# A change to a kernel

A Trainium2 kernel in Tile. Each change is traced through the code before it is run; then its result is given, and at the end why.

## The inputs

From the reference program:

~~~python
D_MODEL = 1024
BATCH = 1
SEQ = 512
DEPTH = 1
DEC_BATCH = 8
DEC_SEQ = 4
PAST_LEN = 512
PAGE_SIZE = 128
D_MIX = D_MODEL
H_ATT = 4
ATT_DQ = 64
ATT_KDIM = 2 * ATT_DQ
ATT_DV = D_MIX // 2 // H_ATT
H_ML = 4
ML_DH = D_MIX // 2 // H_ML
FFN_DIM = 2816
NUM_BUCKETS = 32
MAX_DISTANCE = 128
Q_BLOCK = 128
MLSTM_CHUNK = 64
EPS = 1e-6
D_IN = H_ATT * (2 * ATT_KDIM + ATT_DV) + 4 * H_ML * ML_DH + 2 * H_ML
kernel_name = 'hymba_diffattn_mlstm_macaron_step'
_drawn_inputs = setup_inputs
def setup_inputs(seed: int = 0) -> dict:
    key = jax.random.key(seed)
    ks = jax.random.split(key, 24)
    n_pages = PAST_LEN // PAGE_SIZE
    n_used = DEC_BATCH * n_pages
    n_phys = n_used + n_used // 4
    def nrm(k, shape, s):
        return jax.random.normal(k, shape, jnp.float32) * s
    x_prompt = nrm(ks[0], (BATCH, SEQ, D_MODEL), 1.0)
    x_sample = nrm(ks[1], (DEC_BATCH, DEC_SEQ, D_MODEL), 1.0)
    cache_k = nrm(ks[2], (DEPTH, n_phys, PAGE_SIZE, H_ATT, ATT_KDIM), 1.0)
    cache_v = nrm(ks[3], (DEPTH, n_phys, PAGE_SIZE, H_ATT, ATT_DV), 1.0)
    state_C = nrm(ks[4], (DEPTH, DEC_BATCH, H_ML, ML_DH, ML_DH), 0.1)
    state_n = nrm(ks[5], (DEPTH, DEC_BATCH, H_ML, ML_DH), 0.1)
    state_m = nrm(ks[6], (DEPTH, DEC_BATCH, H_ML), 1.0)
    page_table = jax.random.permutation(ks[7], n_phys)[:n_used].reshape(DEC_BATCH, n_pages).astype(jnp.int32)
    rel_bias = nrm(ks[8], (NUM_BUCKETS, H_ATT), 0.5)
    norm_gains = 1.0 + nrm(ks[9], (DEPTH, 6, D_MODEL), 0.05)
    ffn_w_gate = nrm(ks[10], (DEPTH, 2, D_MODEL, FFN_DIM), D_MODEL ** -0.5)
    ffn_w_up = nrm(ks[11], (DEPTH, 2, D_MODEL, FFN_DIM), D_MODEL ** -0.5)
    ffn_w_down = nrm(ks[12], (DEPTH, 2, FFN_DIM, D_MODEL), FFN_DIM ** -0.5)
    w_in = nrm(ks[13], (DEPTH, D_MODEL, D_IN), D_MODEL ** -0.5)
    b_i = nrm(ks[14], (DEPTH, 1, H_ML), 0.1)
    b_f = jnp.linspace(3.0, 6.0, H_ML, dtype=jnp.float32)[None, None, :] + nrm(ks[15], (DEPTH, 1, H_ML), 0.1)
    b_gates = jnp.concatenate([b_i, b_f], axis=1)
    lam_q = nrm(ks[16], (DEPTH, 2, ATT_DQ), 0.1)
    lam_k = nrm(ks[17], (DEPTH, 2, ATT_DQ), 0.1)
    attn_norm = 1.0 + nrm(ks[18], (DEPTH, ATT_DV), 0.05)
    mlstm_norm = 1.0 + nrm(ks[19], (DEPTH, ML_DH), 0.05)
    w_out = nrm(ks[20], (DEPTH, D_MIX, D_MODEL), D_MIX ** -0.5)
    return {'x_prompt': x_prompt, 'x_sample': x_sample, 'cache_k': cache_k, 'cache_v': cache_v,
            'state_C': state_C, 'state_n': state_n, 'state_m': state_m, 'page_table': page_table,
            'rel_bias': rel_bias, 'norm_gains': norm_gains, 'ffn_w_gate': ffn_w_gate, 'ffn_w_up': ffn_w_up,
            'ffn_w_down': ffn_w_down, 'w_in': w_in, 'b_gates': b_gates, 'lam_q': lam_q, 'lam_k': lam_k,
            'attn_norm': attn_norm, 'mlstm_norm': mlstm_norm, 'w_out': w_out}
def setup_inputs(seed=0):
    import zlib
    import numpy as np
    out = dict(_drawn_inputs(seed))
    spreads = {}
    factors = {'lam_q': 8.0, 'lam_k': 15.978, 'mlstm_norm': 2.971, 'attn_norm': 3.76}
    for name, (base, spread) in spreads.items():
        noise = np.random.default_rng([zlib.crc32(name.encode()), seed]).standard_normal(out[name].shape)
        drawn = base * np.exp(spread * noise) if base else spread * noise
        out[name] = __import__('jax').numpy.asarray(drawn.astype(out[name].dtype))
    for name, factor in factors.items():
        out[name] = (out[name] * factor).astype(out[name].dtype)
    return out
~~~

## The kernel

This version passes the check below. Parts that the changes do not touch are left out, as marked.

~~~python
import math
from contextlib import ExitStack
import numpy as np
import concourse.bass as bass
import concourse.tile as tile
from concourse import mybir
from concourse.bass import IndirectOffsetOnAxis
F32 = mybir.dt.float32
F32R = mybir.dt.float32r
I32 = mybir.dt.int32
AF = mybir.ActivationFunctionType
ALU = mybir.AluOpType
AX = mybir.AxisListType
PSUM = bass.MemoryType.PSUM
D = 1024
SEQ = 512
NB = 8
NT = 4
NS = NB * NT
T = SEQ + NS
HA = 288
HB = T - HA
BLOCKS = (((0, 128), (128, 128), (256, 32)), ((288, 128), (416, 128)))
PAST = 512
PAGE = 128
NPG = PAST // PAGE
H = 4
DH = 128
DQ = 64
FFN = 2816
KT = D // 128
KF = FFN // 128
LATE = 10
WK = 4
A_STEPS = 5
KEPT = 3
# ... lines 37 to 44 stand in the diff
NEG = -1.0e30
LAM0 = 0.8 - 0.6 * math.exp(-0.3 * 0)
def _bucket(n):
    n = np.maximum(n, 0)
    me = NBK // 2
    ratio = np.maximum(n, me).astype(np.float32) / np.float32(me)
    large = me + (np.log(ratio).astype(np.float32) / np.float32(math.log(MAXD / me))
                  * np.float32(NBK - me)).astype(np.int32)
    return np.where(n < me, n, np.minimum(large, NBK - 1))
class _Pack:
    def __init__(self):
        self.cols = {}
        self.parts = []
        self.w = 0
    def add(self, name, a):
        a = np.asarray(a, np.float32)
        self.cols[name] = (self.w, a.shape[0], a.shape[1])
        self.parts.append((self.w, a))
        self.w += a.shape[1]
    def array(self):
# ... lines 65 to 68 left out
def _constants():
    P = np.arange(128)
    base = _Pack()
    base.add("ident", np.eye(128))
# ... lines 73 to 108 left out
class _Side:
# ... lines 110 to 117 left out
    def add(self, name, gen):
        self.queues[name].append(gen)
    def step(self, *names):
        for name in names or self.queues:
            q, act = self.queues[name], self.active[name]
            while q and len(act) < self.width[name]:
                act.append(q.pop(0))
# ... lines 125 to 133 left out
def _take(gen, n):
    for _ in range(n):
# ... lines 136 to 139 left out
class _Builder:
    def __init__(self, tc, ins, outs, ctx):
# ... lines 142 to 146 left out
        self.cb, self.cm, self.cs = _constants()
    def cols(self, half):
        return slice(0, HA) if half == 0 else slice(HA, T)
    def hw(self, half):
        return HA if half == 0 else HB
    def load_raw(self, src, cols):
        nk = src.shape[1]
        t = self.raw.tile([128, 8, 256], F32, name="raw")
        self.nc.sync.dma_start(out=t[:, 0:nk, 0:cols], in_=src)
        return t
    def split(self, raw, nk, c0, pool=None):
        nc = self.nc
        w = []
        for k0 in range(0, nk, WK):
# ... lines 161 to 163 left out
            nc.scalar.copy(out=wh[:, 0:n], in_=s)
# ... lines 165 to 169 left out
    def mm3(self, ps, w, xh, xl, k0, first, last):
        nc = self.nc
        for k, (wh, wl) in enumerate(w):
            st = first and k == 0
            sp = last and k0 + k == last - 1
# ... lines 175 to 183 left out
    def smp_tile(self, half):
        return self.smp.tile([128, 512], F32, name="smp")[:, 0:self.hw(half)]
    def ps_tile(self):
        return self.aux.tile([128, 512], F32, name="aux")
    def table(self):
        self.tc.keep_in_program_order(self.nc.scalar.preload_act_table_set("natural_log_exp_and_others"))
    def rstd_act(self, src, dim, out):
        nc = self.nc
        n = out.shape[0]
        nc.scalar.activation(out=out, in_=src, func=AF.Ln, scale=1.0 / dim, bias=self.eps[0:n, 0:1])
        nc.scalar.activation(out=out, in_=out, func=AF.Exp, scale=-0.5)
    def rstd(self, ss, n, out):
        ps = self.ps_tile()
        self.nc.tensor.matmul(ps[:, 0:n], lhsT=self.ones, rhs=ss, start=True, stop=True)
        self.rstd_act(ps[:, 0:n], D, out)
    def h_tiles(self, half):
        n = self.hw(half)
        return [self.h8.tile([128, KT, HA], F32R, name="h8")[:, :, 0:n] for _ in range(2)]
# ... lines 202 to 229 left out
    def post_evac(self, ps, m, half, gi, first, hold=False):
# ... lines 231 to 267 left out
    def ffn_first(self, li, between=None):
        raws = [self.raw.tile([128, 8, 256], F32, name="raw") for _ in range(2)]
        for sub in range(2):
            cs = slice(sub * 128, sub * 128 + 128)
            for t, w in zip(raws, self.ffn_views(li)):
                self.nc.sync.dma_start(out=t[:, :, cs], in_=w[:, :, cs])
# ... lines 274 to 276 left out
    def ffn_weights(self, li, first=None, skip=0):
        wg, wu, _ = self.ffn_views(li)
        for mc in range(KF // 2):
            cs = slice(mc * 256, mc * 256 + 256)
            if mc == 0:
                rg, ru = first or self.ffn_first(li)
            else:
                rg, ru = self.load_raw(wg[:, :, cs], 256), self.load_raw(wu[:, :, cs], 256)
# ... lines 285 to 290 left out
    def u_tiles(self, li, ctx):
        up = ctx.enter_context(self.tc.tile_pool(name="u%d" % li, bufs=1))
        fp = ctx.enter_context(self.tc.tile_pool(name="ft%d" % li, bufs=2))
        return up.tile([128, KF, T], F32R, name="uh%d" % li), self.u_rows(up, li, 0, KF - LATE), fp
    def u_rows(self, pool, li, m0, m1):
        t = pool.tile([128, m1 - m0, T], F32R, name="ul%d_%d" % (li, m0))
        return [t[:, m, :] for m in range(m1 - m0)]
    def ffn(self, li, hs, ws, gpost, finish, before=None, u=None, lead=None, done=None):
# ... lines 299 to 301 left out
        def weight():
            return ready.pop(0) if ready else next(gen)
        with ExitStack() as ctx:
            uh, ul, fp = u or self.u_tiles(li, ctx)
            sgs = {}
            def gate_out(pg, m, half, early=False):
                n = self.hw(half)
                sg = fp.tile([128, HA], F32, name="sg", bufs=3)[:, 0:n]
                nc.vector.tensor_tensor(out=sg, in0=pg, in1=self.rs(hs, half), op=ALU.mult)
# ... lines 311 to 319 left out
            def upper_out(pu, m, half):
                sl = self.cols(half)
                sg = sgs.pop((m, half))
# ... lines 323 to 325 left out
                nc.scalar.copy(out=uh[:, m, sl], in_=uu)
                nc.vector.tensor_tensor(out=ul[m][:, sl], in0=uu, in1=uh[:, m, sl].bitcast(F32), op=ALU.subtract)
            def gate(m, half, w):
                pg = self.acc_tile(half)
                _run(self.mmh(pg, w, hs, half))
                gate_out(pg, m, half)
# ... lines 332 to 335 left out
            w = [weight() for _ in range(3)]
            pg, pu, pn = done or (self.acc_tile(0), self.smp_tile(0), self.smp_tile(0))
            if not lead:
                first = [self.mmh(p, x, hs, 0) for p, x in zip((pg, pu, pn), w)]
# ... lines 340 to 346 left out
            for k in range(KT):
                if k == (6 if lead else 1):
                    self.rs(hs, 0)
                    gate_out(pg, 0, 0, True)
# ... lines 351 to 372 left out
            self.post_tiles(self.h8, "h8")
            groups = [(k0, min(WK, KF - k0)) for k0 in range(0, KF, WK)]
            def tiles(m):
                cs = slice(m * 128, m * 128 + 128)
                ra = self.raw.tile([128, 16, 128], F32, name="raw")
                nc.sync.dma_start(out=ra, in_=wd[:, 0:16, cs])
                rb = self.raw.tile([128, 16, 128], F32, name="raw")
                nc.sync.dma_start(out=rb[:, 0:6, :], in_=wd[:, 16:22, cs])
# ... lines 381 to 403 left out
    def next_h(self, gi, weights, take):
        hs = [None, None]
        ws = (weights, [])
        def steps():
# ... lines 408 to 410 left out
            ws[1].append(next(weights))
            with self.tc.issue_after(self.last_evac):
                ws[1].extend(next(weights) for _ in range(take - 1))
# ... lines 414 to 419 left out
    def memory(self):
        nc, tc, ec = self.nc, self.tc, self.ctx.enter_context
        self.per = ec(tc.tile_pool(name="per", bufs=1))
        self.h8 = ec(tc.tile_pool(name="h8", bufs=4))
# ... lines 424 to 428 left out
        self.aux = ec(tc.tile_pool(name="auxp", bufs=3, space=PSUM))
        self.smp = ec(tc.tile_pool(name="smpp", bufs=2, space=PSUM))
        per = self.per
        self.X = per.tile([128, KT, T], F32, name="X")
        self.base = per.tile([128, self.cb.w], F32, name="base")
        self.ident = self.base[:, 0:128]
# ... lines 435 to 439 left out
    def setup(self):
# ... lines 441 to 452 left out
        for kk in range(2):
            cs = slice(kk * 512, kk * 512 + 512)
            for b, (t0, n) in enumerate(BLOCKS[0]):
                nc.sync.dma_start(out=xt[0:n, b, cs], in_=xp[t0:t0 + n, cs])
        def second():
            for b, (t0, n) in enumerate(BLOCKS[1]):
                n0 = min(t0 + n, SEQ) - t0
# ... lines 460 to 463 left out
        nc.tensor.transpose(gp[:, 0:48], gt, self.ident[0:48, 0:48])
# ... lines 465 to 470 left out
        def turn(half, k):
            c0 = half * HA
            ps = self.acc_tile(0) if half == 0 and k in (3, 4) else self.ps_tile()
            for b, (t0, n) in enumerate(BLOCKS[half]):
                nc.tensor.transpose(ps[:, t0 - c0:t0 - c0 + n], xt[0:n, 3 * half + b, k * 128:k * 128 + 128],
                                    self.ident[0:n, 0:n])
# ... lines 477 to 481 left out
        def copy(half, k, f):
            f(out=self.X[:, k, self.cols(half)], in_=xps.pop((half, k)))
# ... lines 484 to 486 left out
        ps = self.acc_tile(0), self.smp_tile(0), self.smp_tile(0)
# ... lines 488 to 492 left out
        jobs = {"t": turn, "h": parts, "w": split, "m": step, "s": sums,
                "a": lambda *a: copy(*a, nc.scalar.copy), "d": lambda *a: copy(*a, nc.vector.tensor_copy)}
# ... lines 495 to 503 left out
    def bias_windows(self, space):
        nc = self.nc
        o, r, w = self.cs.cols["oh"]
# ... lines 507 to 510 left out
        ps = self.ps_tile()
# ... lines 512 to 517 left out
    def mix_consts(self, mp, gk):
# ... lines 519 to 522 left out
        w = self.cs.cols["oh"][0]
# ... lines 524 to 531 left out
        pt = gk.tile([128, NB * NPG], I32, name="pt")
        pf = i["page_table"].rearrange("b n -> (b n)")
        nc.gpsimd.dma_start(out=pt, in_=bass.AP(tensor=pf.tensor, offset=pf.offset, ap=[[0, 128], [1, NB * NPG]]))
# ... lines 535 to 538 left out
        def scv(name):
            o, r, w = self.cs.cols[name]
# ... lines 541 to 558 left out
        ps = self.ps_tile()
# ... lines 560 to 566 left out
        ptf = gk.tile([128, NB * NPG], F32, name="ptf")
        nc.vector.tensor_copy(out=ptf, in_=pt)
        nc.vector.tensor_scalar(out=ptf, in0=ptf, scalar1=float(PAGE), scalar2=mcv("pcol"), op0=ALU.mult, op1=ALU.add)
        self.idx = mp.tile([128, NB * NPG], I32, name="idx")
# ... lines 571 to 578 left out
    def gate_weights(self):
# ... lines 580 to 584 left out
        for k0 in range(0, KT, WK):
            wh = self.wt.tile([128, WK, 128], F32R, name="wh")
            nc.gpsimd.memset(wh.bitcast(F32), 0.0)
            for a in range(2):
                s = raw[:, k0:k0 + WK, a * 4:a * 4 + 4]
                d, e = (slice(b, b + 4) for b in (a * 32, 64 + a * 32))
                nc.scalar.copy(out=wh[:, :, d], in_=s)
# ... lines 592 to 604 left out
    def gates(self, mp, gk, ig, lf):
# ... lines 606 to 614 left out
        e = gk.tile([H, T], F32, name="e")
# ... lines 616 to 620 left out
        m = gk.tile([H, T], F32, name="m")
# ... lines 622 to 624 left out
        S = slice(SEQ, T)
        nc.vector.tensor_tensor_scan(b[:, S], self.scv("rstm"), lf[:, S], 0.0, ALU.mult, ALU.add)
        nc.vector.tensor_tensor_scan(m[:, 0:SEQ], lf[:, 0:SEQ], ig[:, 0:SEQ], 0.0, ALU.add, ALU.max)
# ... lines 628 to 637 left out
        nc.gpsimd.dma_start(out=self.o["m_prompt"].rearrange("l o h -> h (l o)"), in_=m[:, SEQ - 1:SEQ])
# ... lines 639 to 641 left out
        row_r = gk.tile([H, T], F32, name="row_r")
        w = gk.tile([H, T], F32, name="row_w")
        nc.vector.tensor_tensor(out=row_r, in0=b, in1=m, op=ALU.subtract)
        nc.vector.tensor_copy(out=w[:, 0:128], in_=row_r[:, 0:128])
        nc.vector.tensor_tensor(out=w[:, 128:512].rearrange("h (c t) -> h c t", c=3),
                                in0=row_r[:, 128:512].rearrange("h (c t) -> h c t", c=3),
                                in1=m[:, 0:384].rearrange("h (c t) -> h c t", c=3)[:, :, 127:128].to_broadcast([H, 3, 128]),
                                op=ALU.add)
        nc.vector.tensor_tensor(out=w[:, S].rearrange("h (b t) -> h b t", b=NB),
                                in0=row_r[:, S].rearrange("h (b t) -> h b t", b=NB),
                                in1=m0.unsqueeze(2).to_broadcast([H, NB, NT]), op=ALU.add)
        nc.scalar.activation(out=w, in_=w, func=AF.Exp)
        ce = gk.tile([36, T], F32, name="ce")
        nc.vector.memset(ce, 0.0)
        nc.vector.tensor_tensor(out=ce[0:4], in0=ig, in1=b, op=ALU.subtract)
        nc.scalar.activation(out=ce[32:36], in_=m, func=AF.Exp, scale=-1.0)
        self.rw = mp.tile([36, 2, SEQ], F32R, name="rw")
        nc.gpsimd.memset(self.rw.bitcast(F32), 0.0)
        for a, row in enumerate((row_r, w)):
            nc.scalar.copy(out=self.rw[0:4, a, :], in_=row[:, 0:SEQ])
            nc.vector.tensor_tensor(out=self.rw[32:36, a, :], in0=row[:, 0:SEQ], in1=self.rw[0:4, a, :].bitcast(F32),
# ... lines 663 to 670 stand in the diff
            nc.tensor.transpose(ps[0:n, c * 36:c * 36 + 36], ce[:, c * 128:c * 128 + n], self.ident[0:36, 0:36])
        pv = ps[:, 0:144].rearrange("p (c x) -> p c x", c=4)
        self.ccol = mp.tile([128, 4, H], F32, name="ccol")
        nc.vector.tensor_copy(out=self.ccol, in_=pv[:, :, 0:H])
        self.ecol = mp.tile([128, 4, H], F32, name="ecol")
        nc.vector.tensor_copy(out=self.ecol, in_=pv[:, :, 32:32 + H])
        cs = gk.tile([NS, H], F32, name="ccols")
        nc.vector.tensor_copy(out=cs, in_=ps[0:NS, 144:144 + H])
        ex = gk.tile([H, 3, H, NS], F32, name="ex")
        dl = self.scv("delta").rearrange("a (h t) -> a h t", h=H)
        es = gk.tile([H, NS], F32, name="es")
        nc.scalar.activation(out=es, in_=m[:, S], func=AF.Exp, scale=-1.0)
        for a, row in enumerate((row_r[:, S], w[:, S], es)):
            nc.vector.tensor_tensor(out=ex[:, a], in0=dl, in1=row.unsqueeze(1).to_broadcast([H, H, NS]), op=ALU.mult)
        yield
        ps = self.ps_tile()
        nc.tensor.matmul(ps[:, 0:256], lhsT=ones[0:H, :], rhs=ex[:, 0:2].rearrange("a b h t -> a (b h t)"), start=True, stop=True)
        nc.tensor.matmul(ps[:, 256:257], lhsT=ex[:, 2].rearrange("a h t -> a (h t)"), rhs=ones[0:H, 0:1], start=True, stop=True)
        self.sw = mp.tile([128, H, NS], F32, name="sw")
        nc.vector.tensor_copy(out=self.sw, in_=ps[:, 128:256].rearrange("p (h t) -> p h t", h=H))
# ... lines 691 to 693 left out
        nc.vector.tensor_tensor(out=ds, in0=ps[0:NS, 0:128].rearrange("p (h t) -> p h t", h=H),
                                in1=cs.unsqueeze(2).to_broadcast([NS, H, NS]), op=ALU.add)
# ... lines 696 to 704 left out
        ps = self.ps_tile()
        nc.tensor.transpose(ps[:, 0:NS], nst, self.ident[0:NS, 0:NS])
# ... lines 707 to 711 left out
    def proj_half(self, w, hs, dst, half, scale):
        ps = self.acc_tile(half)
        _run(self.mmh(ps, w, hs, half))
        self.proj_out(ps, hs, dst, half, scale)
    def proj_out(self, ps, hs, dst, half, scale):
        nc = self.nc
        r = self.rs(hs, half)
        d = dst[:, self.cols(half)]
# ... lines 720 to 722 left out
    def proj_to(self, w, hs, dst, scale):
        for half in range(2):
            self.proj_half(w, hs, dst, half, scale)
            yield
    def tok_major(self, src, dst):
        nc = self.nc
        ps = self.ps_tile()
        for b in range(4):
            nc.tensor.transpose(ps[:, b * 128:b * 128 + 128], src[:, b * 128:b * 128 + 128], self.ident)
        nc.scalar.copy(out=dst, in_=ps.rearrange("p (b d) -> p b d", b=4))
    def head_out(self, y, rows, which):
        nc = self.nc
        ps = self.ps_tile()
        nc.tensor.transpose(ps[:, 0:128], y, self.ident)
        nc.vector.tensor_scalar(out=rows, in0=ps[:, 0:128], scalar1=self.hg[:, which:which + 1], scalar2=None, op0=ALU.mult)
    def attn_head(self, h, k, v, side):
        nc = self.nc
        hd = self.hd
        kt = hd.tile([128, 4, 128], F32, name="kt")
        vt = hd.tile([128, 4, 132], F32, name="vt")
        for qb in range(4):
            side.add("attn", self.attn_block(h, qb, self.X[:, 4 + h, :], k, vt))
        self.tok_major(v, vt[:, :, 0:128])
        nc.gpsimd.dma_start(out=self.o["v_prompt"][0, 0].rearrange("(b p) h d -> p b h d", p=128)[:, :, h, :],
                            in_=vt[:, :, 0:128])
# ... lines 748 to 755 stand in the diff
        return bass.AP(tensor=a.tensor, offset=a.offset, ap=[a.ap[0], [4 * H * 32, 2], [H * 32 + 8, 4], [1, NT]])
    def attn_block(self, h, qb, q, k, vt):
        nc = self.nc
        wk = self.wk
        n = (qb + 1) * 128
        P = []
        z = wk.tile([128, 6], F32, name="z", bufs=6)
        for c in range(2):
# ... lines 764 to 770 stand in the diff
                nc.vector.tensor_tensor_reduce(L[:, 0:f], ps[:, 0:f], strip[:, 0:1].to_broadcast([128, f]), 1.0, -3.0e38,
                                               ALU.add, ALU.max, z[:, 4 + c:5 + c])
            nc.vector.tensor_tensor_reduce(L[:, f:n], ps[:, f:n], strip[:, 256 - n + f:256], 1.0,
                                           z[:, 4 + c:5 + c] if f else -3.0e38, ALU.add, ALU.max, z[:, c:c + 1])
            nc.vector.tensor_scalar_mul(z[:, c:c + 1], z[:, c:c + 1], -1.0)
            nc.scalar.activation(out=L[:, 0:n], in_=L[:, 0:n], func=AF.Exp, bias=z[:, c:c + 1],
                                 accum_out=z[:, 2 + c:3 + c])
            P.append(L)
        nc.vector.reciprocal(out=z[:, 2:4], in_=z[:, 2:4])
        nc.vector.tensor_tensor(out=z[:, 3:4], in0=z[:, 3:4], in1=self.nlam, op=ALU.mult)
        nc.vector.tensor_scalar(out=P[1][:, 0:n], in0=P[1][:, 0:n], scalar1=z[:, 3:4], scalar2=None, op0=ALU.mult)
        nc.vector.scalar_tensor_tensor(out=P[0][:, 0:n], in0=P[0][:, 0:n], scalar=z[:, 2:3], in1=P[1][:, 0:n],
                                       op0=ALU.mult, op1=ALU.add)
        yield
        yield
        ps = self.ps_tile()
        for kb in range(qb + 1):
            nc.tensor.transpose(ps[:, kb * 128:kb * 128 + 128], P[0][:, kb * 128:kb * 128 + 128], self.ident)
        aT = wk.tile([128, 512], F32, name="aT", bufs=2)
        nc.scalar.copy(out=aT[:, 0:n], in_=ps[:, 0:n])
        yield
        po = self.ps_tile()
        for kb in range(qb + 1):
            nc.tensor.matmul(po[:, 0:128], lhsT=aT[:, kb * 128:kb * 128 + 128], rhs=vt[:, kb, 0:128],
                             start=kb == 0, stop=kb == qb)
        y = wk.tile([128, 128], F32, name="y", bufs=3)
        nc.scalar.activation(out=y, in_=po[:, 0:128], func=AF.Square, accum_out=z[:, 4:5])
        self.rstd_act(z[:, 4:5], DH, z[:, 4:5])
        nc.vector.tensor_scalar(out=y, in0=po[:, 0:128], scalar1=z[:, 4:5], scalar2=None, op0=ALU.mult)
        yield
        self.head_out(y, self.X[:, h, qb * 128:qb * 128 + 128], 0)
    def attn_samples(self):
        nc = self.nc
# ... lines 804 to 846 stand in the diff
                    yield
                for src, dst, name in ((self.vas, vtok, "v_sample"), (self.kas, None, "k_sample")):
                    ps = self.smp.tile([128, 512], F32, name="smp")
# ... lines 850 to 856 stand in the diff
            Ls = self.pg.tile([128, PAST + NS], F32, name="Ls", bufs=1)
            z = wk.tile([128, 6], F32, name="z", bufs=6)
            f = PAST - 128
            nc.vector.tensor_tensor_reduce(Ls[:, 0:f], lg[:, 0:f], self.sbias[:, 0:1].to_broadcast([128, f]), 1.0, -3.0e38,
                                           ALU.add, ALU.max, z[:, 3:4])
            nc.vector.tensor_tensor_reduce(Ls[:, f:PAST], lg[:, f:PAST], self.sbias[:, 0:128], 1.0, z[:, 3:4], ALU.add, ALU.max, z[:, 0:1])
            ln = self.smp.tile([128, 512], F32, name="smp")
            for j in range(4):
                for h in range(H):
                    nc.tensor.matmul(ln[32 * h:32 * h + 32, 0:NS], lhsT=self.qz[:, 4 * g + j, h, :], rhs=self.kas[:, h, :],
                                     start=j == 0, stop=j == 3, tile_position=(0, 32 * h))
            nc.vector.tensor_tensor_reduce(Ls[:, PAST:PAST + NS], ln[:, 0:NS], self.sbnew[:, g, :], 1.0, z[:, 0:1],
                                           ALU.add, ALU.max, z[:, 1:2])
            nc.vector.tensor_scalar_mul(z[:, 1:2], z[:, 1:2], -1.0)
            nc.scalar.activation(out=Ls, in_=Ls, func=AF.Exp, bias=z[:, 1:2], accum_out=z[:, 2:3])
            nc.vector.reciprocal(out=z[:, 2:3], in_=z[:, 2:3])
            nc.vector.tensor_tensor(out=z[:, 2:3], in0=z[:, 2:3], in1=self.lamsel, op=ALU.mult)
            s2 = self.pg.tile([128, 128], F32, name="s2", bufs=1)
            nc.vector.tensor_scalar(out=s2, in0=self.mcv("sel2"), scalar1=z[:, 2:3], scalar2=None, op0=ALU.mult)
            yield
            ps = self.smp.tile([128, 512], F32, name="smp")
            for pg in range(NPG):
                nc.tensor.matmul(ps[:, pg * 128:pg * 128 + 128], lhsT=Ls[:, pg * 128:pg * 128 + 128], rhs=s2,
                                 start=True, stop=True)
            aT = self.pg.tile([128, 512], F32, name="saT", bufs=1)
            nc.scalar.copy(out=aT, in_=ps)
            ps2 = self.smp.tile([128, 512], F32, name="smp")
            nc.tensor.matmul(ps2[0:NS, 0:128], lhsT=Ls[:, PAST:PAST + NS], rhs=s2, start=True, stop=True)
            an = self.pg.tile([NS, 128], F32, name="san", bufs=1)
            nc.scalar.copy(out=an, in_=ps2[0:NS, 0:128])
            yield
            po = self.smp.tile([128, 512], F32, name="smp")
            for j in range(4):
                sj = slice(32 * j, 32 * j + 32)
                nc.tensor.matmul(po[sj, :], lhsT=an[:, sj], rhs=vtok, start=True, stop=False, tile_position=(0, 32 * j))
            for pg in range(NPG):
                for j in range(4):
                    sj = slice(32 * j, 32 * j + 32)
                    nc.tensor.matmul(po[sj, :], lhsT=aT[:, pg * 128 + 32 * j:pg * 128 + 32 * j + 32], rhs=vps[j],
                                     start=False, stop=pg == NPG - 1, tile_position=(0, 32 * j))
                if pg < NPG - 1:
                    vps = [page(1, 4 * g + j, pg + 1) for j in range(4)]
                yield
                yield
            y = wk.tile([128, 128], F32, name="y", bufs=3)
# ... lines 902 to 905 left out
            y2 = wk.tile([128, 128], F32, name="y", bufs=3)
# ... lines 907 to 910 left out
            ps = self.smp.tile([128, 512], F32, name="smp")
            nc.tensor.transpose(ps[:, 0:128], y, self.ident)
            src = ps[:, 0:128].rearrange("p (j x) -> p j x", j=4)[:, :, 0:16].rearrange("p j (h t) -> p h j t", h=H)
            dst = self.X[:, 0:H, SEQ + 16 * g:SEQ + 16 * g + 16].rearrange("p h (j t) -> p h j t", j=4)
            nc.vector.tensor_scalar(out=dst, in0=src, scalar1=self.hg[:, 0:1], scalar2=None, op0=ALU.mult)
            yield
    def ml_norm(self, num, den, e, n, z):
        nc = self.nc
        nc.scalar.activation(out=z[:, 0:1], in_=den, func=AF.Abs)
        nc.vector.tensor_tensor(out=z[:, 0:1], in0=z[:, 0:1], in1=e, op=ALU.max)
        nc.vector.reciprocal(out=z[:, 0:1], in_=z[:, 0:1])
        y = self.wk.tile([128, 128], F32, name="y", bufs=3)
        nc.scalar.activation(out=y, in_=num, func=AF.Square, scale=z[:, 0:1], accum_out=z[:, 1:2])
        self.rstd_act(z[:, 1:2], DH, z[:, 1:2])
        nc.vector.tensor_scalar(out=y, in0=num, scalar1=z[:, 0:1], scalar2=z[:, 1:2], op0=ALU.mult, op1=ALU.mult)
        return y
    def ml_head(self, h, q, k, v):
        nc = self.nc
        hd, wk = self.hd, self.wk
        kt = hd.tile([128, 4, 128], F32, name="kt")
        vt = hd.tile([128, 4, 132], F32, name="vt")
# ... lines 932 to 938 stand in the diff
            nc.scalar.activation(out=E[:, c, :], in_=E[:, c, :], func=AF.Exp, bias=self.ccol[:, c, h:h + 1])
        self.tok_major(k, kt)
# ... lines 941 to 947 stand in the diff
        self.tok_major(v, vt[:, :, 0:128])
        yield
        ps = self.ps_tile()
        for c in range(4):
            s = slice(c * 128, c * 128 + 128)
            nc.tensor.matmul(ps[:, s], lhsT=k[:, s], rhs=q[:, s], start=True, stop=True)
        for c in range(4):
            nc.vector.tensor_scalar(out=kt[:, c, :], in0=kt[:, c, :], scalar1=E[:, c, 127:128], scalar2=None, op0=ALU.mult)
        pt = E
        nc.vector.tensor_tensor(out=pt, in0=ps.rearrange("p (c t) -> p c t", c=4), in1=E, op=ALU.mult)
        yield
        C = None
        last = None
        for c in range(4):
            s = slice(c * 128, c * 128 + 128)
            kv = self.ps_tile()
            nc.tensor.matmul(kv[:, 0:130], lhsT=kt[:, c, :], rhs=vt[:, c, 0:130], start=True, stop=True)
            Cn = wk.tile([128, 132], F32, name="C")
            if c == 0:
                nc.vector.tensor_copy(out=Cn[:, 0:130], in_=kv[:, 0:130])
            else:
                nc.vector.scalar_tensor_tensor(out=Cn[:, 0:130], in0=C[:, 0:130], scalar=fw[:, c:c + 1], in1=kv[:, 0:130],
# ... lines 970 to 972 left out
            if c:
                nc.tensor.matmul(num[:, 0:130], lhsT=qw[:, s], rhs=C[:, 0:130], start=False, stop=True)
            z = wk.tile([128, 6], F32, name="z", bufs=6)
            y = self.ml_norm(num[:, 0:128], num[:, 128:129], self.ecol[:, c, h:h + 1], 128, z)
            if last:
                self.head_out(*last)
            last = (y, self.X[:, 4 + h, s], 1)
            C = Cn
            yield
        self.head_out(*last)
        nc.gpsimd.dma_start(out=self.o["C_prompt"][0, 0, h], in_=C[:, 0:128])
        nc.vector.tensor_copy(out=self.nnew[:, NS + h:NS + h + 1], in_=C[:, 128:129])
        if h == H - 1:
            ps = self.ps_tile()
            nc.tensor.transpose(ps[0:H, 0:128], self.nnew[:, NS:NS + H], self.ident)
            nst = wk.tile([128, 128], F32, name="y", bufs=3)[0:H, :]
            nc.vector.tensor_copy(out=nst, in_=ps[0:H, 0:128])
            nc.gpsimd.dma_start(out=self.o["n_prompt"][0, 0], in_=nst)
    def ml_state(self):
        nc = self.nc
# ... lines 993 to 999 stand in the diff
                yield C
    def ml_sample_head(self, h):
        nc = self.nc
        wk = self.wk
        maskb = self.mcv("maskb")
        oC = self.o["C_sample"][0]
        ahead = [next(self.states), next(self.states)]
        ps = self.ps_tile()
        for a in range(2):
            nc.tensor.transpose(ps[0:NS, a * 128:a * 128 + 128], self.sm[:, 1 + a, h, :], self.ident)
        nc.tensor.matmul(ps[0:NS, 256:256 + NS], lhsT=self.sm[:, 1, h, :], rhs=self.sm[:, 0, h, :], start=True, stop=True)
        ks = wk.tile([NS, 128], F32, name="ks", bufs=1)
        nc.vector.tensor_scalar(out=ks, in0=ps[0:NS, 0:128], scalar1=self.wss[:, h:h + 1], scalar2=None, op0=ALU.mult)
        vs = wk.tile([NS, 132], F32, name="vs", bufs=1)
        nc.vector.memset(vs[:, 128:130], 1.0)
        nc.vector.tensor_copy(out=vs[:, 0:128], in_=ps[0:NS, 128:256])
        b0, b1, b2 = (slice(a * NS, a * NS + NS) for a in range(3))
        kr = wk.tile([3 * NS, 128], F32R, name="kr", bufs=1)
        for b in (b0, b2):
            nc.scalar.copy(out=kr[b], in_=ks)
        nc.vector.tensor_tensor(out=kr[b1], in0=ks, in1=kr[b0].bitcast(F32), op=ALU.subtract)
        vr = wk.tile([3 * NS, 128], F32R, name="vr", bufs=1)
        for b in (b0, b1):
            nc.scalar.copy(out=vr[b], in_=vs[:, 0:128])
        nc.vector.tensor_tensor(out=vr[b2], in0=vs[:, 0:128], in1=vr[b0].bitcast(F32), op=ALU.subtract)
        p = wk.tile([NS, NS], F32, name="ps")
# ... lines 1026 to 1028 left out
        nc.vector.tensor_tensor(out=bass.AP(tensor=a.tensor, offset=a.offset, ap=[a.ap[0], [NS + NT, NB], [1, NT]]),
                                in0=self.sm[:, 0, h, :].rearrange("p (b t) -> p b t", b=NB), in1=w, op=ALU.mult)
# ... lines 1031 to 1033 left out
        for q2 in range(2):
            C = ahead[q2]
            for bb in range(4):
                b = 4 * q2 + bb
                nc.tensor.matmul(ns[0:NS, 0:130], lhsT=self.qwm[:, b, :], rhs=C[:, bb, 0:130], start=False, stop=b == NB - 1)
        nc.scalar.copy(out=self.nsb[32 * h:32 * h + 32, 0:130], in_=ns[0:NS, 0:130])
        yield
        for q2 in range(2):
            C = ahead[q2]
            vb = self.pg.tile([3 * NS, 4, 128], F32R, name="vb", bufs=1)
# ... lines 1044 to 1048 left out
            for bb in range(4):
                b = 4 * q2 + bb
                nc.vector.scalar_tensor_tensor(out=C[:, bb, 0:128], in0=C[:, bb, 0:128], scalar=w[:, b, NT - 1:NT],
                                               in1=kv[:, bb * 128:bb * 128 + 128], op0=ALU.mult, op1=ALU.add)
            nc.gpsimd.dma_start(out=oC[4 * q2:4 * q2 + 4, h].rearrange("b d e -> d b e"), in_=C[:, :, 0:128])
        ps = self.ps_tile()
# ... lines 1055 to 1059 left out
    def ml_sample_end(self):
        nc = self.nc
        z = self.wk.tile([128, 6], F32, name="z", bufs=6)
        y = self.ml_norm(self.nsb[:, 0:128], self.nsb[:, 128:129], self.ecs, 128, z)
        yield
        ps = self.ps_tile()
        nc.tensor.transpose(ps[:, 0:128], y, self.ident)
        nc.vector.tensor_scalar(out=self.X[:, H:2 * H, SEQ:T], in0=ps[:, 0:128].rearrange("p (h t) -> p h t", h=H),
                                scalar1=self.hg[:, 1:2], scalar2=None, op0=ALU.mult)
        nc.tensor.transpose(ps[0:NS, 128:256], self.nnew[:, 0:NS], self.ident)
        nst = self.wk.tile([128, 128], F32, name="y", bufs=3)[0:NS, :]
# ... lines 1071 to 1074 left out
        ps = self.acc_tile(half)
# ... lines 1076 to 1090 left out
    def mix(self, hs, ws, gpost, finish, before):
        nc, tc = self.nc, self.tc
        gen, ready = ws
        def weight():
            return ready.pop(0) if ready else next(gen)
        xd = tc.dram_tile([128, KT, T], F32, name="x_keep")
# ... lines 1097 to 1104 left out
        side.queue("smp", 1)
        with ExitStack() as ctx:
            ec = ctx.enter_context
            mp = self.mp = ec(tc.tile_pool(name="mixp", bufs=1))
            hdp = tc.tile_pool(name="hd", bufs=2, side="right")
            self.hd = hdp.__enter__()
            gkp = tc.tile_pool(name="gk", bufs=1)
            def project(*jobs):
                for dst, scale in jobs:
                    yield from self.proj_to(weight(), hs, dst, scale)
            def tile_of(name):
                return self.hd.tile([128, T], F32, name=name)
            def run(g, steps=1, marks=()):
                for _ in g:
                    with ExitStack() as after:
                        for ins in marks:
                            after.enter_context(tc.issue_after(ins))
                        for _ in range(steps):
# ... lines 1123 to 1125 left out
            with gkp as gk:
                side.add("prep", self.mix_consts(mp, gk))
                side.step()
                ig = gk.tile([H, T], F32, name="ig")
                lf = gk.tile([H, T], F32, name="lf")
                k, v = tile_of("k"), tile_of("v")
                w = [weight() for _ in range(3)]
                def gate_rows(ps, half):
                    r, sl = self.rs(hs, half), self.cols(half)
                    low = self.tmp.tile([128, HA], F32, name="sqe")[0:36, 0:self.hw(half)]
                    nc.scalar.copy(out=low, in_=ps[64:100])
# ... lines 1137 to 1139 left out
                for half in range(2):
# ... lines 1141 to 1155 left out
                    for p, dst, scale in ((ps[1], aq[0], asc), (ps[2], k, None)):
                        mark = self.proj_out(p, hs, dst, half, scale)
                side.add("prep", self.gates(mp, gk, ig, lf))
                side.add("prep", self.bias_new(mp))
                run(project((v, None), *((aq[h], asc) for h in range(1, 1 + NQ))), GSTEP, (self.last_mm, mark.ins))
                side.drain()
            self.wk = ec(tc.tile_pool(name="wk", bufs=2))
            self.pg = ec(tc.tile_pool(name="pg", bufs=2))
            self.qz = mp.tile([128, NB, H, 32], F32, name="qz")
            nc.gpsimd.memset(self.qz, 0.0)
            self.kas = mp.tile([128, H, NS], F32, name="kas")
            self.vas = mp.tile([128, H, NS], F32, name="vas")
            self.sm = mp.tile([128, 3, H, NS], F32, name="sm")
            self.qwm = mp.tile([128, NB, NS], F32, name="qwm")
            nc.gpsimd.memset(self.qwm, 0.0)
            self.nsb = mp.tile([128, 132], F32, name="nsb")
            self.nnew = mp.tile([128, NS + H], F32, name="nnew")
            self.states = self.ml_state()
            self.new_keys = 0
            side.add("prep", self.attn_head(0, k, v, side))
            run(project(*((aq[h], asc) for h in range(1 + NQ, H))))
            for h in range(H):
                for c in range(2):
                    nc.gpsimd.tensor_copy(
                        out=self.qz_diag(c, h),
                        in_=aq[h][c * 64:c * 64 + 64, SEQ:T].rearrange("p (g j t) -> p g j t", g=2, j=4))
            side.add("smp", self.attn_samples())
            for h in range(1, H):
                k, v = tile_of("k"), tile_of("v")
                run(project((k, None), (v, None)))
                side.add("prep", self.attn_head(h, k, v, side))
            for h in range(H):
                qkv = [tile_of(n) for n in "qkv"]
# ... lines 1189 to 1195 stand in the diff
            ogs = mp.tile([128, H, NS], F32, name="ogs")
            for h in range(H):
                w = weight()
                og.append(tile_of("qkvq"[h]))
                for half in range(2):
                    self.out_gate(w, hs, half, og[h])
                    side.step()
                    for _ in range(MLX):
                        side.step("ml")
                nc.gpsimd.tensor_copy(out=ogs[:, h, :], in_=og[h][:, SEQ:T])
            for q in ("ml", "prep", "attn"):
                side.drain_queue(q)
            def gated(c0, c1):
                for h in range(H):
                    y = self.X[:, H + h, c0:c1]
                    nc.vector.tensor_tensor(out=y, in0=y, in1=og[h][:, c0:c1], op=ALU.mult)
            gated(0, HA)
            gated(HA, SEQ)
            hdp.__exit__(None, None, None)
            yp = tc.tile_pool(name="y8", bufs=2, side="right")
# ... lines 1216 to 1218 left out
            def mixed(half):
                a, b = self.h_tiles(half)
                for k in range(KT):
                    y = self.X[:, k, self.cols(half)]
                    nc.scalar.copy(out=a[:, k, :], in_=y)
                    nc.vector.tensor_tensor(out=b[:, k, :], in0=y, in1=a[:, k, :].bitcast(F32), op=ALU.subtract)
                ms.append((a, b, None))
            def tiles(last, pool):
                for m in range(last):
# ... lines 1228 to 1231 left out
            ws = [next(gen) for _ in range(KEPT)]
# ... lines 1233 to 1239 left out
            for i in range(KT):
                mat(i, *ws[max(0, i + KEPT - KT)], 0)
                if i < KT - KEPT:
                    ws.pop(0)
                    ws.append(next(gen))
                side.step()
            side.drain()
            y = self.X[:, H:2 * H, SEQ:T]
            nc.vector.tensor_tensor(out=y, in0=y, in1=ogs, op=ALU.mult)
            mixed(1)
        with tc.tile_pool(name="wt2", bufs=(KT - KEPT) * KT // WK) as pool:
# ... lines 1251 to 1261 left out
    def final(self):
# ... lines 1263 to 1265 left out
        xt = [self.h8.tile([128, 2, D], F32, name="h8") for _ in range(2)]
# ... lines 1267 to 1269 left out
        def plain(t0, n, x, kk):
            ps = self.ps_tile()
            for k in range(4):
                nc.tensor.transpose(ps[0:n, k * 128:k * 128 + 128], self.X[:, kk * 4 + k, t0:t0 + n], self.ident)
            nc.scalar.copy(out=x[:, kk * 512:kk * 512 + 512], in_=ps[0:n, :])
# ... lines 1275 to 1280 left out
        def turn(half, i, kk, ks):
            t0, n, _ = blocks[half][i]
            c0 = t0 - half * HA
            if (half, i, kk) not in tps:
                tps[half, i, kk] = self.ps_tile() if half and i else self.smp.tile([128, 512], F32, name="smp")
            for k in ks:
                nc.tensor.transpose(tps[half, i, kk][0:n, k * 128:k * 128 + 128],
                                    self.yt[half][:, kk * 4 + k, c0:c0 + n], self.ident)
        def out(half, i, kk, r, dma):
            t0, n, x = blocks[half][i]
            xv = x[:, kk * 512:kk * 512 + 512]
            nc.vector.scalar_tensor_tensor(out=xv, in0=tps.pop((half, i, kk))[0:n, :], scalar=r, in1=xv,
                                           op0=ALU.mult, op1=ALU.add)
            n0 = min(t0 + n, SEQ) - t0
            cs = slice(kk * 512, kk * 512 + 512)
            if n0 < n:
                nc.scalar.dma_start(out=ys[:, cs], in_=xv[n0:n])
            dma.dma_start(out=yp[t0:t0 + n0, cs], in_=xv[0:n0])
        def sums(half, i, ss, out, start, stop):
            t0, n, _ = blocks[half][i]
# ... lines 1301 to 1317 left out
        ps = self.acc.tile([128, 512], F32, name="acc")
# ... lines 1319 to 1344 left out
_OUTS = [('y_prompt', (1, SEQ, D)), ('y_sample', (NB, NT, D)),
         ('k_prompt', (1, 1, SEQ, H, 128)), ('v_prompt', (1, 1, SEQ, H, 128)),
# ... lines 1347 to 1367 left out
~~~

## The check

Each version is built for the chip and then run in the instruction-level simulator with its race detector on. The run must end, and the outputs must be finite and agree with the reference within bounds. A version can fail by a data race, a semaphore race, a deadlock, NaN or inf, wrong values, a read of memory that it has not written, or a refusal by the build. The simulator fills memory that was never written with NaN and refuses most reads of bytes that still belong to an earlier tile. Tile gives a tile its slot at its first write; tiles of one tag take their slots in the order in which the code first writes them, while other ready work may be reordered; a deadlock over slots is found when the kernel is built. The race detector takes semaphore waits and drains, with what follows from them, as order. Queue order serves between TensorE's matmuls and transposes, except in the row-tile case below; on another engine it does not order a compute instruction's write after an earlier compute instruction's read, whatever the distance. It also counts as data races, when nothing orders them, two engines on one PSUM bank and 32-partition quadrant, reads included; two matmuls from different row tiles of one tiling mode into one bank and quadrant; and two Pool instructions in which different Q7 cores both read or both write the same 16 partitions, the cores being counted from each operand's start partition. A wait on an engine's compute instruction covers its earlier compute instructions. Most reads of SBUF or PSUM bytes last written under another tensor's name are refused, padding included.

## Change 1, to the kernel above

~~~diff
--- before.py
+++ after.py
@@ -37,8 +37,9 @@
 TAIL = 3
 SETUP = "t00 t01 t02 t03 t04 h00 h01 a00 h02 a01 t05 h03 a02 t06 t07 w00 m04 h04 w04 w10 d03 h05 a05 m14 h06 w14 d04 a06 h07 a07 t10 t11 m04 t12 m14 w20 w24 h10 d10 m21 t13 h11 d11 m21 t14 h12 d12 m21 t15 h13 d13 m21 t16 h14 d14 m21 t17 h15 d15 m21 h16 d16 m21 h17 d17 m21 s01"
 MLX = 1
-NQ = 3
-GSTEP = 1
+NQ = 2
+GSTEP = 2
+AHEAD = 3
 NBK = 32
 MAXD = 128
 EPS = 1e-6
@@ -663,8 +664,8 @@
                                     op=ALU.subtract)
         self.sel36 = mp.tile([36, H, 128], F32R, name="sel36")
         nc.vector.tensor_copy(out=self.sel36, in_=self.scv("sel36").rearrange("p (h x) -> p h x", h=H))
-        yield
-        yield
+        for _ in range(6):
+            yield
         ps = self.ps_tile()
         for c in range(5):
             n = 128 if c < 4 else NS
@@ -748,8 +749,8 @@
         yield
         self.tok_major(k, kt)
         nc.gpsimd.dma_start(out=self.o["k_prompt"][0, 0].rearrange("(b p) h d -> p b h d", p=128)[:, :, h, :], in_=kt)
-        nc.gpsimd.tensor_copy(out=self.kas[:, h, :], in_=k[:, SEQ:T])
-        nc.gpsimd.tensor_copy(out=self.vas[:, h, :], in_=v[:, SEQ:T])
+        nc.vector.tensor_copy(out=self.kas[:, h, :], in_=k[:, SEQ:T])
+        nc.vector.tensor_copy(out=self.vas[:, h, :], in_=v[:, SEQ:T])
         self.new_keys += 1
     def qz_diag(self, c, h):
         a = self.qz[c * 64:c * 64 + 64, 0, h, 4 * c:4 * c + 4]
@@ -764,7 +765,7 @@
             ps = self.ps_tile()
             nc.tensor.matmul(ps[:, 0:n], lhsT=q[c * 64:c * 64 + 64, qb * 128:qb * 128 + 128],
                              rhs=k[c * 64:c * 64 + 64, 0:n], start=True, stop=True)
-            L = wk.tile([128, 512], F32, name="L", bufs=4)
+            L = wk.tile([128, 512], F32, name="L", bufs=5)
             f = max(n - 256, 0)
             strip = self.strip[:, h, :]
             if f:
@@ -804,43 +805,39 @@
         wk = self.wk
         caches = [self.i[n][0].rearrange("n p h d -> (n p) (h d)") for n in ("cache_k", "cache_v")]
         def page(which, b, pg):
-            if which:
-                t = self.pg.tile([128, 512], F32, name="pgv", bufs=4)
-            else:
-                t = self.pg.tile([128, 512], F32, name="pgin", bufs=3)
+            t = self.pg.tile([128, 512], F32, name="pgin", bufs=7)
             nc.gpsimd.indirect_dma_start(out=t[:, 0:512], out_offset=None, in_=caches[which],
                                          in_offset=IndirectOffsetOnAxis(ap=self.idx[:, b * NPG + pg:b * NPG + pg + 1], axis=0))
             return t[:, 0:512]
         vtok = self.mp.tile([NS, H, 128], F32, name="vas_tok")
-        todo = [(g, pg, j) for g in range(2) for pg in range(NPG) for j in range(4)]
-        ahead = [page(0, 4 * g + j, pg) for g, pg, j in todo[:2]]
+        todo = [(g, 2 * p + e, j) for g in range(2) for p in range(NPG // 2) for j in range(4) for e in range(2)]
+        ahead = [page(0, 4 * g + j, pg) for g, pg, j in todo[:AHEAD]]
         dm = self.mcv("dmask")
         for g in range(2):
             lg = self.smp.tile([128, 512], F32, name="smp")
             last = None
-            def scores(pg, j, kT):
+            def scores(p, j, kT):
                 for h in range(H):
-                    nc.tensor.matmul(lg[32 * h:32 * h + 32, pg * 128:pg * 128 + 128], lhsT=self.qz[:, 4 * g + j, h, :],
-                                     rhs=kT[:, h * 128:h * 128 + 128], start=j == 0, stop=j == 3,
-                                     tile_position=(0, 32 * h))
-            for pg in range(NPG):
+                    nc.tensor.matmul(lg[32 * h:32 * h + 32, p * 256:p * 256 + 256], lhsT=self.qz[:, 4 * g + j, h, :],
+                                     rhs=kT[:, h, :], start=j == 0, stop=j == 3, tile_position=(0, 32 * h))
+            for p in range(NPG // 2):
                 for j in range(4):
-                    kp = ahead.pop(0)
-                    i = todo.index((g, pg, j)) + 2
-                    if i < len(todo):
-                        ahead.append(page(0, 4 * todo[i][0] + todo[i][2], todo[i][1]))
-                    ps = self.smp.tile([128, 512], F32, name="smp")
-                    for h in range(H):
-                        nc.tensor.transpose(ps[:, h * 128:h * 128 + 128], kp[:, h * 128:h * 128 + 128], self.ident)
-                    kT = self.pg.tile([128, 512], F32, name="pgT", bufs=2)
-                    nc.scalar.copy(out=kT, in_=ps)
+                    kT = self.pg.tile([128, H, 256], F32, name="pgT", bufs=2)
+                    for e in range(2):
+                        kp = ahead.pop(0)
+                        i = todo.index((g, 2 * p + e, j)) + AHEAD
+                        if i < len(todo):
+                            ahead.append(page(0, 4 * todo[i][0] + todo[i][2], todo[i][1]))
+                        ps = self.smp.tile([128, 512], F32, name="smp")
+                        for h in range(H):
+                            nc.tensor.transpose(ps[:, h * 128:h * 128 + 128], kp[:, h * 128:h * 128 + 128], self.ident)
+                        nc.scalar.copy(out=kT[:, :, e * 128:e * 128 + 128], in_=ps.rearrange("p (h k) -> p h k", h=H))
                     if last:
                         scores(*last)
-                    last = (pg, j, kT)
-                    if j % 2:
-                        yield
-                if pg == NPG - 2:
-                    vps = [page(1, 4 * g + jj, 0) for jj in range(4)]
+                    last = (p, j, kT)
+                    if p == 1 and j == 1:
+                        vps = [page(1, 4 * g + jj, 0) for jj in range(4)]
+                    yield
             scores(*last)
             if g == 0:
                 while self.new_keys < H:
@@ -850,7 +847,7 @@
                     for h in range(H):
                         nc.tensor.transpose(ps[0:NS, h * 128:h * 128 + 128], src[:, h, :], self.ident)
                     if dst is None:
-                        dst = self.pg.tile([128, 512], F32, name="pgT", bufs=2)[0:NS, :].rearrange("p (h d) -> p h d", h=H)
+                        dst = self.pg.tile([128, H, 256], F32, name="pgT", bufs=2)[0:NS, :, 0:128]
                     nc.scalar.copy(out=dst, in_=ps[0:NS, :].rearrange("p (h d) -> p h d", h=H))
                     nc.gpsimd.dma_start(out=self.o[name][0].rearrange("b t h d -> (b t) h d"), in_=dst)
                     yield
@@ -932,7 +929,7 @@
         nc.vector.memset(vt[:, :, 128:130], 1.0)
         br = self.ps_tile()
         nc.tensor.matmul(br, lhsT=self.sel36[:, h, :], rhs=self.rw[:, 0, :], start=True, stop=True)
-        E = wk.tile([128, 4, 128], F32, name="E", bufs=2)
+        E = wk.tile([128, 512], F32, name="L", bufs=5).rearrange("p (c t) -> p c t", c=4)
         nc.vector.tensor_tensor(out=E, in0=br.rearrange("p (c t) -> p c t", c=4),
                                 in1=self.mcv("tri").unsqueeze(1).to_broadcast([128, 4, 128]), op=ALU.add)
         for c in range(4):
@@ -941,7 +938,7 @@
         yield
         bw = self.ps_tile()
         nc.tensor.matmul(bw, lhsT=self.sel36[:, h, :], rhs=self.rw[:, 1, :], start=True, stop=True)
-        qw = wk.tile([128, 512], F32, name="E", bufs=2)
+        qw = wk.tile([128, 512], F32, name="L", bufs=5)
         nc.vector.tensor_tensor(out=qw[:, 128:512], in0=q[:, 128:512], in1=bw[:, 128:512], op=ALU.mult)
         fw = wk.tile([128, 4], F32, name="fw")
         nc.vector.tensor_copy(out=fw, in_=bw.rearrange("p (c t) -> p c t", c=4)[:, :, 127])
@@ -993,7 +990,7 @@
         sC = self.i["state_C"][0]
         for h in range(H):
             for q2 in range(2):
-                C = self.pg.tile([128, 4, 132], F32, name="cs", bufs=3)
+                C = self.pg.tile([128, 4, 132], F32, name="cs", bufs=2)
                 nc.gpsimd.dma_start(out=C[:, :, 0:128], in_=sC[4 * q2:4 * q2 + 4, h].rearrange("b d e -> d b e"))
                 nc.gpsimd.tensor_copy(out=C[:, :, 128:130],
                                       in_=self.ncol[:, 16 * q2:16 * q2 + 16].rearrange("p (b h) -> p b h", h=H)[:, :, h:h + 1].to_broadcast([128, 4, 2]))
@@ -1189,7 +1186,7 @@
                 run(project(*zip(qkv, (None, msc, None))))
                 side.add("ml", self.ml_head(h, *qkv))
                 for a, src in enumerate(qkv):
-                    nc.gpsimd.tensor_copy(out=self.sm[:, a, h, :], in_=src[:, SEQ:T])
+                    nc.vector.tensor_copy(out=self.sm[:, a, h, :], in_=src[:, SEQ:T])
                 side.add("mls", self.ml_sample_head(h))
             side.add("mls", self.ml_sample_end())
             og = []
~~~

### Trace

1. The hunks, in order.
 - Constants: NQ 3→2, GSTEP 1→2, AHEAD=3.
 - `gates`: two yields become six.
 - `attn_head`: the copies to `kas`/`vas` move from Pool to Vector.
 - `attn_block`: tag `L` goes from 4 to 5 slots.
 - `attn_samples`: `pgv`(4)+`pgin`(3) become `pgin`(7). `pgT` becomes [128,4,256]. Scores run over 256 columns per page pair, in `smp` PSUM.
 - `k_sample` staging takes the new `pgT` shape.
 - `ml_head`: E and qw move from tag `E`(2) to tag `L`.
 - `ml_state`: `cs` 3→2.
 - `mix`: `sm` copies move to Vector.

2. NQ. Weights leave `weight()` as gates, q0, k, v, q1, q2, and then q3 through `range(1 + NQ, H)` = range(3,4), which used to be empty. The order in the stream is unchanged. Could q3 be read before it is projected? `attn_head(0)` is queued before q3, but its blocks read `self.X[:, 4 + h, :]` with h=0. The `qz_diag` loop over all h follows the `run(project(...))`. Closed. The attention output rows written meanwhile are X[:, 0], not X[:, 7].

3. GSTEP and the yields. `run(project((v, None), ...), GSTEP, ...)` makes 3 projections × 2 halves = 6 trips, two steps each. Could `gates` be unfinished when `gk` closes? `side.drain()` stands inside `with gkp`, so the remaining yields are used up there. The six yields sit between writes to `ce`, `rw`, `sel36` and `ps = self.ps_tile()`; among the printed lines no PSUM tile is taken before them and used after them. `ce` and `row_r` are one-slot tiles, and live on. Closed.

4. Copies moved to Vector. `kas`, `vas` and `sm` are SBUF fp32 [128,32] slices and the sources are SBUF tiles, which is legal for Vector. Who waits? The matmul on `self.kas[:, h, :]` and the transposes of `src[:, h, :]` are tracked by Tile through the tiles. `self.new_keys += 1` still follows both copies in trace order, so `while self.new_keys < H` admits the readers after all four heads. Closed.

5. Page order. `todo` for g=0 starts (0,0,0),(0,1,0),(0,0,1),(0,1,1): page e=0, e=1 for each j. The consumer pops at (g, 2p+e, j) in the same nesting g,p,j,e, and appends entry i+3.
 - First trip: pops entry 0, loads entry 3.
 - Middle, g=0 p=1 j=3 e=1: entry 15, loads entry 18 = (1,0,1).
 - Last: entry 31, 34 ≥ 32, no load. Three prefetched, 29 appended, 32 popped. Every page meets its own index.

6. `pgin` slots. In the usual trip kp + 2 ahead + 1 new = 4. At p=1, j=1, `vps` adds 4 to 3 ahead: 7. At j=2, e=0, kp is popped and the next page is requested before kp's transposes: kp + 2 + 4 + 1 = 8 against 7 slots. Does this lock? The eighth first write waits for one release. kp's accessors are its load, which is earlier, and four transposes into `ps`, which need an `smp` slot and not the new page. The transposes are ready work that may go ahead, so kp is released and the load follows. The same holds for e=1 and j=3.
 After the key loop of g=0, 3 ahead + 4 values = 7. `vps = [page(1, 4 * g + j, pg + 1) ...]` is traced after the matmuls that read the old four, and those depend on `aT`, `an` and `vtok`, not on a later page. No cycle.

7. `smp` has two slots. `lg` holds one; each `ps` is released by its scalar copy before the next. After scores, `lg` and `ln` make two, and `lg`'s last read is before `ln`. `lg` needs no third slot.

8. `pgT`, two slots. The new kT is written while `last` holds the other; `scores(*last)` follows, and the next kT can then take the freed slot. `scores(*last)` after the loop precedes the staging tile `dst`. Both halves `kT[:, :, e*128:...]` are written before `rhs=kT[:, h, :]` reads all 256. The staging copy fills [0:32, :, 0:128] and the DMA reads exactly that, so no padding is read.

9. Scores in PSUM. Output columns p*256..p*256+255 inside a 512-column bank, quadrant h. Order: (0,0)…(0,3),(1,0)…(1,3), since `scores` lags one trip but never reorders. The (1,0) start clears the bits of the whole bank in that quadrant. As the Trainium skill's PSUM page states, only bits are cleared and unwritten bytes keep their data; group p=0 is already finished with j=3. The row position is 0 throughout, so no two row tiles meet. Column p*256 + e*128 equals page (2p+e)*128, the layout the `Ls` reduction expects.

10. Tag `L`, five slots. An attention block takes two and keeps P[0] until its transposes two yields on; an ml head keeps E and qw to its last chunk. The queue widths stand in omitted lines. With two blocks in flight: 1 + 2 + 2 = 5. With three: 2 + 2 + 2 = 6. Would the sixth lock? It waits for an earlier P[0], whose transposes need an `aux` slot and neither the blocked L nor its block. The blocked tile holds one of three `aux` banks. An ml head already holding E and qw needs no further L, so its kv/num work can turn over the rest. A new head's E comes only after the previous head's last reads, which return two slots. No cycle shows on the printed lines, though the margin rests on widths not shown.

11. E is now an AP: `E[:, c, 127:128]` and `pt = E` slice it the same way. qw writes 128:512 and is read for `if c:` only, so the unwritten 0:128 is never touched. Attention blocks read only 0:n of L.

12. `cs` with two slots: head h takes both through `ahead`; the next head's loads wait for head h's output DMAs, traced earlier if heads run singly. That wait points backward; the queue width is unseen.

13. Space per partition: L +2048, E −4096, pgT +4096, cs −2112, pages 7 against 7. Net −64 bytes, so no growth.

14. Weighing. Values, indices and accumulation close outright. The riskiest new access is the eighth `pgin` request at p=1, j=2, closed by the transposes of kp, which need nothing from the new page. Sharing `L` is second, with unseen widths. The forecast is a pass, the residual risk being a slot deadlock at build.

Verdict before the run: it passes the check (chance of passing: 79 in 100).

### Result

The version passed the check.

## Why change 1 passed

A near version deadlocked:

~~~text
DeadlockException: Deadlock detected!
Tile vs_7348 (needed by I-7349, InstMemset from kernel.py::1011) is waiting for a slot of tag 'vs' (without tag= or offset=, a tile's tag is its name) of pool 'wk' (bufs=1); all of that tag's slots are held by vs_6856.
Tile cs_7339 (needed by I-7340, InstDMACopy from kernel.py::994) is waiting for a slot of tag 'cs' (without tag= or offset=, a tile's tag is its name) of pool 'pg' (bufs=3); all of that tag's slots are held by cs_6844, cs_6847, cs_7336.
[cut]
~~~

From that version to this one (the hunks that bear on the fault; 7 others are left out):

~~~diff
--- before.py
+++ after.py
@@ -823,5 +823,5 @@
             for p in range(NPG // 2):
                 for j in range(4):
-                    kT = self.pg.tile([128, H, 256], F32, name="pgT", bufs=1)
+                    kT = self.pg.tile([128, H, 256], F32, name="pgT", bufs=2)
                     for e in range(2):
                         kp = ahead.pop(0)
@@ -848,5 +848,5 @@
                         nc.tensor.transpose(ps[0:NS, h * 128:h * 128 + 128], src[:, h, :], self.ident)
                     if dst is None:
-                        dst = self.pg.tile([128, H, 256], F32, name="pgT", bufs=1)[0:NS, :, 0:128]
+                        dst = self.pg.tile([128, H, 256], F32, name="pgT", bufs=2)[0:NS, :, 0:128]
                     nc.scalar.copy(out=dst, in_=ps[0:NS, :].rearrange("p (h d) -> p h d", h=H))
                     nc.gpsimd.dma_start(out=self.o[name][0].rearrange("b t h d -> (b t) h d"), in_=dst)
~~~

The tightest place is the first two trips of the key loop. `smp` has two PSUM slots, and by the stated Tile rule `lg` takes its slot at its first write, in `scores(*last)`. That call comes only at j=1, after four `ps` tiles of the same tag. What keeps it right is `name="pgT", bufs=2` on `kT`: the j=1 copies land in the second slot, both `ps` tiles are released, `lg` gets a slot, and `scores` then frees the j=0 `kT`.

The near version has `bufs=1` there. The j=1 `kT` waits for the j=0 `kT`, whose readers are the matmuls into `lg`. `lg` waits behind the two j=1 `ps` tiles, and both wait to be copied into the j=1 `kT`. That is a cycle on printed lines.

The message shows only victims in the sample heads: `vs_7348` behind `vs_6856`, and `cs_7339` behind `cs_6844`, `cs_6847` and `cs_7336`. One head stopped with its tiles held. What stopped it is not shown: lines of the sample head are left out and the message is cut. The near version differs in seven more hunks that are not printed, and by the message it has `cs` at three slots; no run separates these from the `pgT` change. Tile finds this while building, so nothing reaches a chip.

The trace in hindsight. The forecast was right. Step 8 decided it by giving the new `kT` a slot beside `last`, but it did not join that count to `smp`. Step 7 is false where it says "`lg` holds one": in the first two trips `lg` holds none, because four `ps` tiles are first written before `scores` writes it. The claimed riskiest access, the eighth `pgin` request, recounts to eight against seven and is closed as stated.

Step 10 rested on unseen queue widths and step 12 on heads running singly. The pass settles both doubts for this schedule: five `L` slots and two `cs` slots suffice. The sum of −64 bytes recounts correctly.

To carry over. When a staging tile's slots change in a loop whose consumer lags one trip, list the first writes of every tag the consumer needs: a late first write of an accumulator can queue behind tiles that wait for the staging slot.
